# Time-step (dt) projection with packed high and low weight halves, and rebalanced engine work in the last output rows

A Trainium2 kernel in Tile, reviewed for correctness before it was run.

## The reference

~~~python
import jax, jax.numpy as jnp
from jax import lax
import numpy as np
D_MODEL = 2048
BATCH = 1
SEQ = 512
DEPTH = 1
CHUNK = 64
D_SSM = D_MODEL
SSM_HEAD_DIM = 64
SSM_HEADS = D_SSM // SSM_HEAD_DIM
SSM_GROUPS = 8
HEADS_PER_GROUP = SSM_HEADS // SSM_GROUPS
D_STATE = 128
SSM_CONV = 4
D_XBC = D_SSM + 2 * SSM_GROUPS * D_STATE
NORM_GROUPS = 8
D_CONV = D_MODEL
CONV_GROUPS = 32
CONFORMER_KERNEL = 31
D_MIX = D_SSM + D_CONV
SPLITS = [D_SSM, D_SSM + D_XBC, D_SSM + D_XBC + SSM_HEADS,
          D_SSM + D_XBC + SSM_HEADS + D_CONV, D_SSM + D_XBC + SSM_HEADS + 2 * D_CONV]
D_IN = D_SSM + D_XBC + SSM_HEADS + 3 * D_CONV
EPS = 1e-5
kernel_name = "hybrid_ssd_conformer_conv_trunk"
def rmsnorm(x, w):
    xf = x.astype(jnp.float32)
    y = xf * lax.rsqrt(jnp.mean(xf * xf, axis=-1, keepdims=True) + EPS)
    return (y * w.astype(jnp.float32)).astype(x.dtype)
def causal_depthwise_conv(x, w, b):
    k, c = w.shape
    y = lax.conv_general_dilated(x, w[:, None, :].astype(x.dtype), window_strides=(1,),
                                 padding=[(k - 1, 0)], dimension_numbers=('NWC', 'WIO', 'NWC'),
                                 feature_group_count=c)
    return y + b.astype(x.dtype)
def ssd_chunked(x, dt, a, bmat, cmat):
    b, l, h, p = x.shape
    g, n = bmat.shape[-2:]
    r = h // g
    c = l // CHUNK
    q = CHUNK
    xf = x.astype(jnp.float32)
    xdt = (xf * dt[..., None]).reshape(b, c, q, g, r, p)
    adt = jnp.moveaxis((dt * a).reshape(b, c, q, g, r), 2, -1)
    a_cs = jnp.cumsum(adt, axis=-1)
    bc = bmat.astype(jnp.float32).reshape(b, c, q, g, n)
    cc = cmat.astype(jnp.float32).reshape(b, c, q, g, n)
    causal = jnp.tril(jnp.ones((q, q), dtype=bool))
    seg = a_cs[..., :, None] - a_cs[..., None, :]
    decay = jnp.exp(jnp.where(causal, seg, -jnp.inf))
    cb = jnp.einsum('bclgn,bcsgn->bcgls', cc, bc)
    y_diag = jnp.einsum('bcgls,bcgrls,bcsgrp->bclgrp', cb, decay, xdt)
    decay_states = jnp.exp(a_cs[..., -1:] - a_cs)
    states = jnp.einsum('bcsgn,bcgrs,bcsgrp->bcgrpn', bc, decay_states, xdt)
    chunk_decay = jnp.exp(a_cs[..., -1])
    def step(carry, inp):
        st, dec = inp
        return carry * dec[..., None, None] + st, carry
    init = jnp.zeros((b, g, r, p, n), jnp.float32)
    _, prev = lax.scan(step, init, (jnp.moveaxis(states, 1, 0), jnp.moveaxis(chunk_decay, 1, 0)))
    prev = jnp.moveaxis(prev, 0, 1)
    y_off = jnp.einsum('bclgn,bcgrpn,bcgrl->bclgrp', cc, prev, jnp.exp(a_cs))
    return (y_diag + y_off).reshape(b, l, h, p)
def hybrid_layer(h, norm_w, w_in, ssm_conv_w, ssm_conv_b, dt_bias, a_log, d_skip, ssm_norm_w,
                 conf_conv_w, conf_conv_b, ln_w, ln_b, w_out):
    b, l, _ = h.shape
    u = rmsnorm(h, norm_w)
    proj = jnp.einsum('bld,de->ble', u, w_in.astype(u.dtype))
    z, xbc, dt_raw, cv, ca, cg = jnp.split(proj, SPLITS, axis=-1)
    xbc = jax.nn.silu(causal_depthwise_conv(xbc, ssm_conv_w, ssm_conv_b))
    xs, bm, cm = jnp.split(xbc, [D_SSM, D_SSM + SSM_GROUPS * D_STATE], axis=-1)
    dt = jax.nn.softplus(dt_raw.astype(jnp.float32) + dt_bias.astype(jnp.float32))
    a = -jnp.exp(a_log.astype(jnp.float32))
    xh = xs.reshape(b, l, SSM_HEADS, SSM_HEAD_DIM)
    y = ssd_chunked(xh, dt, a, bm.reshape(b, l, SSM_GROUPS, D_STATE),
                    cm.reshape(b, l, SSM_GROUPS, D_STATE))
    y = y + d_skip.astype(jnp.float32)[:, None] * xh.astype(jnp.float32)
    yz = (y.reshape(b, l, D_SSM) * jax.nn.silu(z.astype(jnp.float32))).reshape(b, l, NORM_GROUPS, -1)
    yz = yz * lax.rsqrt(jnp.mean(yz * yz, axis=-1, keepdims=True) + EPS)
    y_ssd = yz.reshape(b, l, D_SSM) * ssm_norm_w.astype(jnp.float32)
    glu = cv * jax.nn.sigmoid(ca)
    cc = causal_depthwise_conv(glu, conf_conv_w, conf_conv_b).astype(jnp.float32)
    mu = jnp.mean(cc, axis=-1, keepdims=True)
    var = jnp.mean(jnp.square(cc - mu), axis=-1, keepdims=True)
    cc = (cc - mu) * lax.rsqrt(var + EPS) * ln_w.astype(jnp.float32) + ln_b.astype(jnp.float32)
    y_conv = jax.nn.silu(cc) * jax.nn.silu(cg.astype(jnp.float32))
    mixed = jnp.concatenate([y_ssd, y_conv], axis=-1).astype(h.dtype)
    return h + jnp.einsum('ble,ed->bld', mixed, w_out.astype(h.dtype))
def setup_inputs(seed: int = 0) -> dict:
    key = jax.random.key(seed)
    ks = jax.random.split(key, 16)
    f32 = jnp.float32
    x = jax.random.normal(ks[0], (BATCH, SEQ, D_MODEL), f32)
    norm_w = 1.0 + 0.02 * jax.random.normal(ks[1], (DEPTH, D_MODEL), f32)
    w_in = jax.random.normal(ks[2], (DEPTH, D_MODEL, D_IN), f32) * D_MODEL ** -0.5
    ssm_conv_w = jax.random.normal(ks[3], (DEPTH, SSM_CONV, D_XBC), f32) * SSM_CONV ** -0.5
    ssm_conv_b = 0.02 * jax.random.normal(ks[4], (DEPTH, D_XBC), f32)
    dt0 = jnp.exp(jax.random.uniform(ks[5], (DEPTH, SSM_HEADS), f32,
                                     minval=float(np.log(1e-3)), maxval=float(np.log(1e-1))))
    dt_bias = dt0 + jnp.log(-jnp.expm1(-dt0))
    a_log = jnp.log(jax.random.uniform(ks[6], (DEPTH, SSM_HEADS), f32, minval=1.0, maxval=16.0))
    d_skip = 1.0 + 0.02 * jax.random.normal(ks[7], (DEPTH, SSM_HEADS), f32)
    ssm_norm_w = 1.0 + 0.02 * jax.random.normal(ks[8], (DEPTH, D_SSM), f32)
    conf_conv_w = jax.random.normal(ks[9], (DEPTH, CONFORMER_KERNEL, D_CONV), f32) * CONFORMER_KERNEL ** -0.5
    conf_conv_b = 0.02 * jax.random.normal(ks[10], (DEPTH, D_CONV), f32)
    ln_w = 1.0 + 0.02 * jax.random.normal(ks[11], (DEPTH, D_CONV), f32)
    ln_b = 0.02 * jax.random.normal(ks[12], (DEPTH, D_CONV), f32)
    w_out = jax.random.normal(ks[13], (DEPTH, D_MIX, D_MODEL), f32) * D_MIX ** -0.5
    final_norm_w = 1.0 + 0.02 * jax.random.normal(ks[14], (D_MODEL,), f32)
    return {"x": x, "norm_w": norm_w, "w_in": w_in, "ssm_conv_w": ssm_conv_w,
            "ssm_conv_b": ssm_conv_b, "dt_bias": dt_bias, "a_log": a_log, "d_skip": d_skip,
            "ssm_norm_w": ssm_norm_w, "conf_conv_w": conf_conv_w, "conf_conv_b": conf_conv_b,
            "ln_w": ln_w, "ln_b": ln_b, "w_out": w_out, "final_norm_w": final_norm_w}
def reference(x, norm_w, w_in, ssm_conv_w, ssm_conv_b, dt_bias, a_log, d_skip, ssm_norm_w,
              conf_conv_w, conf_conv_b, ln_w, ln_b, w_out, final_norm_w):
    h = x
    for i in range(DEPTH):
        h = hybrid_layer(h, norm_w[i], w_in[i], ssm_conv_w[i], ssm_conv_b[i], dt_bias[i], a_log[i],
                         d_skip[i], ssm_norm_w[i], conf_conv_w[i], conf_conv_b[i], ln_w[i], ln_b[i],
                         w_out[i])
    return rmsnorm(h, final_norm_w)
_first_inputs = setup_inputs
def setup_inputs(seed=0):
    import zlib
    import numpy as np
    out = dict(_first_inputs(seed))
    spreads = {}
    factors = {'norm_w': 2.997,
     'ssm_conv_b': 18.008,
     'd_skip': 61.928,
     'ssm_norm_w': 36.374,
     'conf_conv_b': 6.899,
     'ln_w': 25.572,
     'ln_b': 25.147,
     'final_norm_w': 7.792}
    for name, (base, spread) in spreads.items():
        noise = np.random.default_rng([zlib.crc32(name.encode()), seed]).standard_normal(out[name].shape)
        drawn = base * np.exp(spread * noise) if base else spread * noise
        out[name] = __import__('jax').numpy.asarray(drawn.astype(out[name].dtype))
    for name, factor in factors.items():
        out[name] = (out[name] * factor).astype(out[name].dtype)
    return out
_narrow_inputs = setup_inputs
def setup_inputs(seed=0):
    out = dict(_narrow_inputs(seed))
    wider = {'d_skip': 8.96, 'ssm_norm_w': 4.63, 'ln_w': 4.61, 'ln_b': 4.64, 'final_norm_w': 3.14}
    for name, times in wider.items():
        mean = out[name].mean()
        out[name] = (mean + times * (out[name] - mean)).astype(out[name].dtype)
    return out
_drawn_inputs = setup_inputs
def setup_inputs(seed=0):
    import zlib
    import numpy as np
    out = dict(_drawn_inputs(seed))
    spreads = {}
    factors = {}
    for name, (base, spread) in spreads.items():
        noise = np.random.default_rng([zlib.crc32(name.encode()), seed]).standard_normal(out[name].shape)
        drawn = base * np.exp(spread * noise) if base else spread * noise
        out[name] = __import__('jax').numpy.asarray(drawn.astype(out[name].dtype))
    for name, factor in factors.items():
        out[name] = (out[name] * factor).astype(out[name].dtype)
    return out
~~~

## The kernel before

This version passed the check below.

Parts that the change does not touch are left out, as marked.

~~~python
import heapq
from contextlib import contextmanager
import numpy as np
import concourse.bass as bass
import concourse.tile as tile
from concourse import mybir
from concourse.masks import make_identity
from concourse._compat import with_exitstack
F32 = mybir.dt.float32
F16 = mybir.dt.float16
BF16 = mybir.dt.bfloat16
I32 = mybir.dt.int32
U16 = mybir.dt.uint16
AF = mybir.ActivationFunctionType
ALU = mybir.AluOpType
PSUM = bass.MemoryType.PSUM
DRAM = bass.MemoryType.DRAM
P = 128
S = 512
D = 2048
KT = D // P
TT = S // P
NH = 32
NG = 8
HG = NH // NG
GC = D // NG
KC = 31
EPS = 1e-5
PAIRS = (3, 3, 3, 3, 3, 1, 0, 0)
FORMS_AT = 5
TWO = ((), (3, 4, 5), (6, 7, 8))
LAG = {"pe": {"dve": 196.0, "act": 170.0, "pool": 240.0, "sp": 200.0},
# ... lines 33 to 36 left out
START_NS = 20000.0
N_WARM = 10
PIECES = 4
COLD_NS = 9000.0
CHUNKS = (((0, 1024, True), (1024, 1536, True), (1536, 2048, False)), ((0, 1024, True), (1024, 2048, True)),
          ((0, 2048, True),))
H = S // 2
ORDER = (0, 1, 2, 3)
N_PLAIN = 2
OWN = (0, 1)
OUT = ((2, (0, 2, 1, 3, 4, 5, 6, 7)), (0, (2, 3, 4, 5, 6, 7)), (1, (2, 3, 4, 5, 6, 7)), (3, (2, 3, 4, 5, 6, 7)))
LAST = (0, 1)
FIRST_SQUARES = 22
N_LAST = len(LAST)
SEVEN = (("q1", "m11", 0), ("q6", "s2", 5), ("q7", "s3", 4), ("q5", "s1", 3), ("q2", "m12", 2), ("q4", "m22", 6), ("q3", "s4", 1))
CORE = ("q1", "q6", "q7", "q5")
BANKS = (("q1", "pp"), ("q6", "ps"), ("q7", "pp"), ("q5", "ps"), ("q2", "pp"), ("q4", "ps"), ("q3", "pst"), ("q8", "pk"))
SSD_ROOM = {2: (("x0", 2), ("x0", 2), ("x1", 2)), 3: (("x1", 2), ("bT", 1), ("cT", 1))}
FORM_ROOM = ((("m", 2), ("m", 2), ("cumb", 1)), (("more", 1), ("mu", 1), ("prev", 2)), (("glu", 4),) * 3, (("glu", 4), ("xdt", 2), ("bt16", 1)))
U_FORMS = (("s1", "lo", (("m", 2, 4), ("m", 2, 4))), ("s2", "lo", (("x0", 2, 4), ("x0", 2, 4))), ("s3", "lo", (("x1", 2, 4), ("x1", 2, 4))),
           ("s4", "lo", (("bT", 1, 4), ("cT", 1, 4))), ("s1", "hi", (("cumb", 1, 4), ("more", 1, 4))),
           ("s2", "hi", (("prev", 2, 2), ("prev", 2, 2), ("xdt", 2, 2), ("xdt", 2, 2))), ("s3", "hi", (("z", 1, 8),)), ("s4", "hi", (("y", 1, 8),)))
U_FROM = {"s1": ("m22", "m21", ALU.subtract), "s2": ("m11", "s1", ALU.add), "s3": ("m11", "m21", ALU.subtract), "s4": ("m12", "s2", ALU.subtract)}
PART = {"m11": (0, 0), "m21": (0, 1), "m12": (1, 0), "m22": (1, 1)}
ALONE, SUMMED = ("q1", "q2", "q3"), ("q6", "q7", "q5", "q4")
N_SINGLE = 4
N_PARTS = 2
CUTS = ((((0, 1024),), ((1024, 2048),)), (((0, 512), (512, 1024)), ((1024, 1536), (1536, 2048))))
LN_AT = (6, 8, 9, 11, 14)
SSD_NS = 5500.0
AHEAD_NS = 4000.0
SLACK_NS = 4000.0
class Split:
    def __init__(self, hi, lo, inv):
        self.hi, self.lo, self.inv = hi, lo, inv
    def cols(self, a, b):
        return self.hi[:, a:b], self.lo[:, a:b]
class Op:
    def __init__(self, index, engine, call, cost, moved):
        self.index, self.engine, self.call, self.cost, self.moved = index, engine, call, cost, moved
        self.preds, self.succs, self.due, self.begin, self.end, self.left, self.ready = {}, [], None, 0.0, 0.0, 0, 0.0
        self.banks, self.main, self.port = [], False, False
    def length(self):
        return self.cost if self.moved is None else self.cost + 2500.0 + self.moved / 360.0
# ... lines 81 to 83 left out
class Room:
    def __init__(self, whole=False):
        self.writes, self.reads, self.ops, self.whole = [], [], [], whole
        self.sums, self.singles, self.held = None, [], {}
# ... lines 88 to 93 left out
class Program:
    def __init__(self):
        self.ops, self.rooms, self.tags, self.pe_ns, self.shift, self.slack = [], {}, {}, START_NS, 0.0, 0.0
    def tile(self, pool, tag, bufs, x, whole):
        assert x.tensor.name not in self.rooms
        room = self.rooms[x.tensor.name] = Room(whole)
        self.tags.setdefault((pool, tag), (bufs, []))[1].append(room)
    def add(self, engine, call, cost, moved, outs, ins, start, stop):
# ... lines 102 to 105 left out
        for x in ins:
            room = self.rooms.get(x.tensor.name)
            if room is None:
                continue
            lo, hi = room.extent(x)
            for a, b, w in room.writes:
                if a < hi and lo < b:
                    op.after(w, lag(w))
            room.reads.append((lo, hi, op))
            room.ops.append(op)
            if room.whole and engine in ("act", "dve"):
                op.banks.append(room)
        for x in outs:
            room = self.rooms.get(x.tensor.name)
            if room is None:
                continue
# ... lines 122 to 175 left out
    def times(self):
# ... lines 177 to 193 left out
        while n < len(self.ops):
            best = None
            for e, (waiting, now) in queues.items():
                while waiting and waiting[0][0] <= free[e]:
                    op = heapq.heappop(waiting)[2]
                    heapq.heappush(now, (op.due, op.index, op))
# ... lines 200 to 204 left out
            if not now:
                while waiting and waiting[0][0] <= t:
                    op = heapq.heappop(waiting)[2]
                    heapq.heappush(now, (op.due, op.index, op))
# ... lines 209 to 286 left out
class Pool:
    def __init__(self, program, pool, name, bufs, whole):
        self.program, self.pool, self.name, self.bufs, self.whole = program, pool, name, bufs, whole
    def tile(self, shape, dtype, name, bufs=None):
        x = self.pool.tile(shape, dtype, name=name, **({"bufs": bufs} if bufs else {}))
        self.program.tile(self.name, name, bufs or self.bufs, x, self.whole)
        return x
class Kernel:
# ... lines 295 to 314 left out
    def pool(self, name, bufs, **kw):
        pool = self.ctx.enter_context(self.tc.tile_pool(name=name, bufs=bufs, **kw))
# ... lines 317 to 320 left out
    def small(self, name, n=1, dtype=F32):
        return self.tiny.tile([P, n], dtype, name=name)
    def th(self):
        return self.wk.tile([P, S], F32, name="th", bufs=3)
# ... lines 325 to 333 left out
    def rsqrt1(self, x):
# ... lines 335 to 342 left out
        return a
    def total(self, x):
        self.n_totals += 1
        ps = self.pk_tile[:, self.n_totals - 1:self.n_totals]
        self.nc.tensor.matmul(ps, self.ones16, x.bitcast(BF16)[:, 1:2], start=True, stop=True)
        return ps
    def scales(self, m, bound=0, keep=None):
        g = self.nc.gpsimd
        e = self.small("sc_e", 1, I32)
# ... lines 352 to 356 left out
        return sc.bitcast(F32), inv.bitcast(F32)
    def low(self, lo, x, sc, hi):
        self.v.scalar_tensor_tensor(lo, x, sc, hi, op0=ALU.mult, op1=ALU.subtract)
    def mm(self, out, pairs):
        n = len(pairs)
        for i, (l, r) in enumerate(pairs):
            for j, (a, b) in enumerate(((l[0], r[0]), (l[0], r[1]), (l[1], r[0]))):
                self.nc.tensor.matmul(out, a, b, start=(i == 0 and j == 0), stop=(i == n - 1 and j == 2))
    def ut(self, k, a=0, b=S):
        return self.u[0][:, k, a:b], self.u[1][:, k, a:b]
    def load(self, it):
        it["raw"] = []
        for ap in it["w"]:
            w = self.raw.tile([P, 2048], F32, name="raw")[:, :ap.shape[1]]
            self.nc.sync.dma_start(w, ap)
            it["raw"].append(w)
    def prepare(self, it, pieces=1, bound=0):
# ... lines 374 to 376 left out
        for k, w in enumerate(it["raw"]):
            hi = self.wsp.tile([P, 2048], F16, name="w_h", bufs=4)[:, :w.shape[1]]
# ... lines 379 to 385 left out
        for w, hi in zip(it["raw"], his):
            lo = self.wsp.tile([P, 2048], F16, name="w_l", bufs=4)[:, :w.shape[1]]
# ... lines 388 to 392 left out
        it["parts"] = [Split(hi, lo, it["inv"]) for hi, lo in zip(his, los)]
    def undo(self, it, *factors, name="inv"):
        got = []
        for i, f in enumerate(factors):
# ... lines 397 to 400 left out
    def undo_taps(self, it, w, factor, name, load=False):
        x = self.small("inv_t")
        self.nc.gpsimd.tensor_scalar(x, it["inv"], self.u_inv, factor, op0=ALU.mult, op1=ALU.mult)
        t = self.wk.tile([P, w.shape[-1]], F32, name=name, bufs=4)
# ... lines 405 to 414 left out
    def split_u(self, early=False):
        self.u_forms = {}
        if early:
            rooms = [self.mix.tile([P, 4 * S], F16, name=f"mix{x}{i}") for i in (2, 3) for x in "hl"]
            for _ in range(2):
                both = self.ccp.tile([P, 4 * S], F32, name="cc").bitcast(F16)
                rooms += [both[:, :4 * S], both[:, 4 * S:]]
        for part in ("lo", "hi"):
            for f in ("s1", "s2", "s3", "s4"):
# ... lines 424 to 428 left out
                for n, (tag, bufs, _) in enumerate(tags):
                    shape = {"z": [P, TT, GC], "y": [P, TT, GC]}.get(tag, [P, GC if per == 2 else S])
                    t = self.wk.tile(shape, F32, name=tag, **({} if tag in "zy" else {"bufs": bufs}))
# ... lines 432 to 443 left out
    def prepare_pair(self, it):
        self.prepare(it, bound=1)
        sums = [self.wsp.tile([P, 2048], F16, name="w_h", bufs=4) for _ in range(2)]
        room = self.wtp.tile([P, 2, 4, H], F32, name="wt").rearrange("p k b n -> p (k b n)").bitcast(F16)
# ... lines 448 to 455 left out
    def project_pair(self, it):
        whole = [self.pp.tile([P, S], F32, name="pp") for _ in range(2)]
        if it.get("early"):
            rest = [self.pst.tile([P, S], F32, name="pst"), self.pp.tile([P, S], F32, name="pp")]
        else:
            rest = [self.ps.tile([P, S], F32, name="ps") for _ in range(2)]
# ... lines 462 to 476 left out
    def take_pair(self, *takes):
        def take(it):
            v, half = self.v, lambda x, h: x[:, h * H:(h + 1) * H]
            (b0, b1), (r0, r1) = it["whole"], it["rest"]
            x, y = self.th(), self.wk.tile([P, S], F32, name="glu", bufs=4)
# ... lines 482 to 492 left out
    def constants(self):
        nc, t, c = self.nc, self.t, self.const
        self.pk_tile, self.n_totals = self.pk.tile([P, 512], F32, name="pk"), 0
        self.kept, self.n_cols = c.tile([P, 128], F32, name="kept"), 0
        self.ones, self.ident = (c.tile([P, P], F32, name=name) for name in ("ones", "ident"))
        with self.program.first(3):
            make_identity(nc, self.ident)
            warm = c.tile([P, 1], F32, name="warm")
# ... lines 501 to 503 left out
        self.ones16 = c.tile([P, P], BF16, name="ones16")
        nc.vector.memset(self.ones16, 1.0)
        self.tri = self.wk.tile([P, GC], F32, name="xdt", bufs=2)[:, :P]
# ... lines 507 to 509 left out
        self.mask = c.tile([P, P], F32, name="mask")
# ... lines 511 to 513 left out
    def constant(self, name, shape, eng):
        x = self.const.tile(shape, F32, name="c_" + name)
        eng.dma_start(x, self.t[name])
        return x
    def more_constants(self):
        nc = self.nc
        load = lambda name, shape: self.constant(name, shape, nc.gpsimd)
        rows = self.const.tile([P, 3, NH], F32, name="rows")
# ... lines 522 to 529 left out
    def squares_of(self, w, name):
        c = self.const
        j, s = c.tile([P, KT], F32, name=name + "_j"), c.tile([P, 1], F32, name=name + "_q")
        self.nc.scalar.activation(j, w, AF.Square, accum_out=s)
        return s
    def norm_scale(self, w, total, bound, name):
        sc, inv = self.scales(total, bound, name)
        ws = self.const.tile([P, KT], F32, name=name + "_w")
        self.nc.gpsimd.tensor_scalar_mul(ws, w, sc)
        return ws, inv
    def input_norm(self):
        nc, v, H = self.nc, self.v, S // 2
        self.u = [self.big.tile([P, KT, S], F16, name=f"big{i}") for i in range(2)]
        ss = self.const.tile([P, TT, 3], F32, name="ss")
        diag = self.wk.tile([P, TT, P], F32, name="m", bufs=2)
        half = lambda q: slice(q * D // 2, (q + 1) * D // 2)
        xs = []
        with self.program.first(2):
            for i in range(TT):
                x = self.ccp.tile([P, D], F32, name="cc")
# ... lines 550 to 564 left out
        def norm(i, x):
            junk = self.mix.tile([P, D], F16, name=f"mixh{i}").bitcast(BF16)
            cuts = CHUNKS[min(i, 2)]
            for q, (a, b, on_act) in enumerate(cuts):
                to = ss[:, i, q:q + 1]
                if on_act:
                    nc.scalar.activation(junk[:, a:b], x[:, a:b], AF.Square, accum_out=to)
                else:
                    v.scalar_tensor_tensor(junk[:, a:b], x[:, a:b], 1.0, x[:, a:b], op0=ALU.mult, op1=ALU.mult,
                                           accum_out=to)
            if i == 0:
                ps = self.pst.tile([P, S], F32, name="pst")
                for n in range(N_WARM):
                    nc.tensor.matmul(ps, self.ones16, junk[:, :S], start=True, stop=True)
            ms = EPS
            for q in range(len(cuts)):
                part, ms = ms, self.small("msq")
                v.tensor_scalar(ms, ss[:, i, q:q + 1], 1.0 / D, part, op0=ALU.mult, op1=ALU.add)
            v.tensor_scalar_mul(diag[:, i, :], self.ident, self.rsqrt1(ms))
# ... lines 584 to 590 left out
        banks = [pool.tile([P, S], F32, name=name) for pool, name in pools]
        it["ps"] = self.pp.tile([P, S], F32, name="pp")
# ... lines 593 to 596 left out
        def turn(n):
            if n < steps:
                h, k = divmod(n, KT)
                for i in range(2):
                    nc.tensor.matmul(place(n)[:, i * P:(i + 1) * P], xs[2 * h + i][:, k * P:(k + 1) * P],
                                     diag[:, 2 * h + i, :], start=True, stop=True)
        for n in range(room):
            turn(n)
        for n in range(steps):
            h, k = divmod(n, KT)
            hi, lo = self.ut(k, h * H, (h + 1) * H)
            nc.scalar.activation(hi, place(n), AF.Copy, scale=self.norm_ws[:, k:k + 1])
            self.low(lo, place(n), self.norm_ws[:, k:k + 1], hi)
            if n % 2:
                turn(n + room - 1)
                turn(n + room)
            self.project_tile(it, k, h * H, (h + 1) * H)
    def project_tile(self, it, k, lo=0, hi=S):
        l, r = it["parts"][0].cols(k * P, (k + 1) * P), self.ut(k, lo, hi)
        for j, (a, b) in enumerate(((l[0], r[0]), (l[1], r[0]), (l[0], r[1]))):
            self.nc.tensor.matmul(it["ps"][:, lo:hi], a, b, start=(k == 0 and j == 0), stop=(k == KT - 1 and j == 2))
    def project(self, it):
        it["ps"] = self.pp.tile([P, S], F32, name="pp")
        for k in range(KT):
            self.project_tile(it, k)
    def project_dt(self, it):
        it["ps"] = self.pp.tile([P, S], F32, name="pp")
        w = it["parts"][0]
        for i in range(TT):
            self.mm(it["ps"][:, i * NH:(i + 1) * NH],
                    [(self.ut(k, i * P, (i + 1) * P), w.cols(k * NH, (k + 1) * NH)) for k in range(KT)])
    def project_z(self, it):
        it["ps"] = [self.pp.tile([P, S], F32, name="pp") for _ in range(2)]
        for i in range(TT):
            self.mm(it["ps"][i // 2][:, (i % 2) * GC:(i % 2 + 1) * GC],
                    [(self.ut(k, i * P, (i + 1) * P), it["parts"][k // 8].cols((k % 8) * GC, (k % 8 + 1) * GC))
                     for k in range(KT)])
    def take_dt(self, it):
        nc, c, v = self.nc, self.const, self.v
        sh = [P, TT, NH]
        bc = lambda row: row.unsqueeze(1).broadcast_to(sh)
        flat = lambda x: x.rearrange("p t h -> p (t h)")
        room = self.wk.tile([P, 8, TT, NH], F32, name="z")
        raw, ex, q, w2, acc, dt, adt = (room[:, i] for i in range(7))
        psv = it["ps"][:, :TT * NH].rearrange("p (t h) -> p t h", t=TT)
        v.scalar_tensor_tensor(raw, psv, self.undo(it, 1.0)[0], bc(self.dt_bias), op0=ALU.mult, op1=ALU.add)
        nc.scalar.activation(ex, raw, AF.Abs)
        nc.scalar.activation(ex, ex, AF.Exp, scale=-1.0)
        got, ssq = [], self.squares_of(self.snw, "snw")
        ea = self.a_log
        nc.scalar.activation(ea, self.a_log, AF.Exp)
        v.tensor_scalar_add(q, ex, 2.0)
# ... lines 649 to 656 left out
        v.tensor_tensor(acc, acc, q, op=ALU.mult)
        v.scalar_tensor_tensor(dt, raw, 0.0, acc, op0=ALU.max, op1=ALU.add)
        v.scalar_tensor_tensor(adt, dt, -1.0, bc(ea), op0=ALU.mult, op1=ALU.mult)
        def sums():
            pc = self.ps.tile([P, S], F32, name="ps")
            nc.tensor.matmul(pc[:, 0:P], self.tri, flat(adt), start=True, stop=True)
            nc.tensor.matmul(pc[:, P:2 * P], self.ones, flat(adt), start=True, stop=True)
            got.append(pc)
            got.append(self.total(ssq))
        sums()
        T = lambda name: c.tile(sh, F32, name=name)
# ... lines 668 to 670 left out
        self.dth, self.dcd, self.expa, self.dtot = T("dth"), T("dcd"), T("expa"), T("dtot")
        v.tensor_tensor(raw, tot, self.cum, op=ALU.subtract)
        nc.scalar.activation(raw, raw, AF.Exp)
        nc.scalar.activation(ex, self.cum, AF.Exp)
        nc.scalar.activation(self.dtot, tot, AF.Exp)
        v.tensor_scalar_mul(self.dth, dt, 0.5)
        self.dh = self.d_skip
        v.tensor_scalar_mul(self.dh, self.d_skip, 0.5)
        v.scalar_tensor_tensor(self.dcd, dt, 0.25, raw, op0=ALU.mult, op1=ALU.mult)
        v.tensor_scalar_mul(self.expa, ex, 0.5)
        self.y_scale, self.y_inv = self.scales(got[1], 6, "snw")
        for m in self.mixed[:4]:
            m.inv = self.y_inv
        self.half_lnb = c.tile([P, KT], F32, name="half_lnb")
        v.tensor_scalar_mul(self.half_lnb, self.ln_b, 0.5)
        def turn():
            pt = self.ps.tile([P, S], F32, name="ps")
            for i in range(TT):
                nc.tensor.transpose(pt[:NH, i * P:(i + 1) * P], self.cum[:, i, :], self.ident)
            got.append(pt)
        turn()
        ct = self.th()[:NH]
        v.tensor_copy(ct, got[2][:NH])
        self.cum_rows = self.dram.tile([NH, S], F32, name="cum_rows")
        nc.sync.dma_start(self.cum_rows, ct)
    def conv4(self, name, ct):
        def take(it):
            nc, v, ps = self.nc, self.v, it["ps"]
            taps = self.undo_taps(it, self.conv4_w[:, ct, :], 1.0, "taps4")
            acc = self.wk.tile([P, S], F32, name=name, bufs=2 if name[0] == "x" else 1)
# ... lines 701 to 706 left out
            if name[0] != "x":
                v.scalar_tensor_tensor(acc, th, 1.0, acc, op0=ALU.add, op1=ALU.mult)
                self.group[name] = acc
                if name == "bT":
                    self.group["bt"] = self.wk.tile([P, 2, 3 * P], U16, name="bt16")
# ... lines 712 to 714 left out
            self.group[name] = self.wk.tile([P, S], F32, name=name, bufs=2).bitcast(U16).rearrange("p (k n) -> p k n", k=2)
            self.turned(th, acc, self.group[name])
        return take
    def turned(self, x, room, to):
        half = room.bitcast(U16)
        self.nc.scalar.copy(half.rearrange("p (k n) -> p k n", k=2), x.bitcast(U16).rearrange("p (n k) -> p k n", k=2))
        self.nc.sync.dma_start(to.rearrange("p k (b t) -> p (k b) t", t=P), half, transpose=True)
    def take_z(self, g):
        def take(it):
            z = self.wk.tile([P, TT, GC], F32, name="z")
# ... lines 725 to 736 left out
    def take_cv(self, ct):
        def take(it):
            nc, v = self.nc, self.v
            if ct % 4 == 0:
                self.cc.append(self.ccp.tile([P, 4 * S], F32, name="cc"))
            taps = self.undo_taps(it, self.t["conf_w"][ct], 0.5, "taps31", load=True)
            gl = self.wk.tile([P, S], F32, name="glu", bufs=4)
# ... lines 744 to 749 left out
            if ct == 0:
                self.lnsum = self.wk.tile([P, S], F32, name="mu")
# ... lines 752 to 757 left out
    def ssd(self, g):
# ... lines 759 to 761 left out
        y = wk.tile([P, TT, GC], F32, name="y")
# ... lines 763 to 767 left out
        def rows(c):
            r = wk.tile([P, HG, P], F32, name="cumb", bufs=1)
# ... lines 770 to 776 left out
        def first(c):
            pt = self.ps.tile([P, S], F32, name="ps")
            nc.tensor.matmul(pt[:, 3 * P:], bT[:, cs(c)], cT[:, cs(c)], start=True, stop=True)
            st["pt"] = pt
        def after_first(c):
            pt, m = st["pt"], wk.tile([P, HG, P], F32, name="m", bufs=2)
# ... lines 783 to 789 left out
            st["xdt"] = xdt = wk.tile([P, GC], F32, name="xdt", bufs=2)
            yc = y[:, c, :]
            v.tensor_tensor(v4(xdt), v4(yc), hb(self.dth[:, c, hs]), op=ALU.mult)
            cb = wk.tile([P, GC], F32, name="yo")[:, :P]
            v.tensor_tensor(cb, pt[:, 3 * P:], self.mask, op=ALU.mult)
            if c < TT - 1:
                st["xdd"] = xdd = wk.tile([P, GC], F32, name="xdd")
                for _, hh, hc in heads:
                    nc.scalar.activation(xdd[:, hc], yc[:, hc], AF.Copy, scale=self.dcd[:, c, hh:hh + 1])
                st["bt"] = bt = wk.tile([P, P], F32, name="btok")
# ... lines 800 to 804 left out
        def second(c):
            st["py"] = py = self.ps.tile([P, S], F32, name="ps")
            if c < TT - 1:
                st["pn"] = pn = self.ps.tile([P, S], F32, name="ps")
# ... lines 809 to 814 left out
        def after_second(c):
            py = st["py"]
            if c < TT - 1:
                nxt = wk.tile([P, GC], F32, name="prev", bufs=2)
# ... lines 819 to 825 left out
            if c > 0:
                yo = wk.tile([P, GC], F32, name="yo")
# ... lines 828 to 834 left out
            junk = wk.tile([P, GC], F32, name="yo").bitcast(BF16)
# ... lines 836 to 849 left out
        weight = wk.tile([P, GC], F32, name="xdd")
# ... lines 851 to 868 left out
    def center(self, part):
        nc, v, late = self.nc, self.v, self.program.loose
        if part == 0:
            ps = self.pst.tile([P, S], F32, name="pst")
            nc.tensor.matmul(ps, self.ones, self.lnsum, start=True, stop=True)
            self.mu = self.wk.tile([P, S], F32, name="mu")
            with late():
                nc.scalar.activation(self.mu, ps, AF.Copy, scale=1.0 / D)
            self.sq = self.wk.tile([P, S], F32, name="glu", bufs=4)
        acc = self.sq
        for ct in range(4 * part, 4 * part + 4):
            c = self.cc_tile(ct)
            v.tensor_tensor(c, c, self.mu, op=ALU.subtract)
            sq = acc if ct == 0 else self.wk.tile([P, S], F32, name="glu", bufs=4)
# ... lines 883 to 886 left out
    def normalize(self):
        nc, v = self.nc, self.v
        vps = self.pst.tile([P, S], F32, name="pst")
# ... lines 890 to 892 left out
        self.rstd = self.rsqrt(self.wk.tile([P, S], F32, name="mu"), ms, self.th())
    def take_cg(self, ct):
        def take(it):
# ... lines 896 to 901 left out
            lv = wk.tile([P, S], F32, name="glu", bufs=4)
# ... lines 903 to 908 left out
            junk = wk.tile([P, S], F32, name="glu", bufs=4).bitcast(BF16)[:, :S]
# ... lines 910 to 920 left out
    def split_conv(self, p):
# ... lines 922 to 930 left out
        if p == 0:
            hi = wk.tile([P, 4 * S], F16, name="z")
            lo = wk.tile([P, 4 * S], F16, name="y")
        else:
            both = self.ccp.tile([P, 4 * S], F32, name="cc").bitcast(F16)
# ... lines 936 to 949 left out
    def form_room(self, tag, bufs):
        if tag == "prev" or tag == "xdt":
            return [self.wk.tile([P, GC], F32, name=tag, bufs=bufs).bitcast(F16) for _ in range(2)]
        if tag == "bt16":
            return (self.wk.tile([P, 2, 3 * P], U16, name=tag).rearrange("p k n -> p (k n)").bitcast(F16)[:, :S],
                    self.wk.tile([P, GC], F32, name="xdd").bitcast(F16))
        f = self.wk.tile([P, S], F32, name=tag, bufs=bufs).bitcast(F16)
# ... lines 957 to 962 left out
    def split_ssd(self, p):
# ... lines 964 to 969 left out
        a, b, c = wk.tile([P, S], F32, name="m", bufs=2), wk.tile([P, S], F32, name="m", bufs=2), wk.tile([P, S], F32, name="cumb", bufs=1)
        def combine(to, room, x, y, op):
            v.tensor_tensor(view(to), hi[x], hi[y], op=op)
            v.tensor_tensor(view(room), lo[x], lo[y], op=op)
            v.tensor_tensor(to, to, room, op=ALU.add)
        def add(to, x, y, op):
            v.tensor_tensor(view(to), hi[x], view(y), op=op)
            v.tensor_tensor(view(to), view(to), lo[x], op=ALU.add)
# ... lines 978 to 999 left out
    def sum_squares(self, d, n, on_act):
        def take(it):
            if n == 0:
                self.w_sums = self.col(8)
            w = self.raw.tile([P, 2048], F32, name="raw")
# ... lines 1005 to 1027 left out
    def prepare_plain(self, d, joint):
        def prepare(it):
# ... lines 1030 to 1032 left out
            hi, lo = self.wsp.tile([P, 2048], F16, name="w_h", bufs=4), self.wsp.tile([P, 2048], F16, name="w_l", bufs=4)
# ... lines 1034 to 1037 left out
    def prepare_seven(self, d):
        def prepare(it):
# ... lines 1040 to 1042 left out
            t = self.wtp.tile([P, 2, 4, H], F32, name="wt")
# ... lines 1044 to 1049 left out
            for k in range(2):
                hi = self.wsp.tile([P, 2048], F16, name="w_h", bufs=4)
# ... lines 1052 to 1055 left out
            los = [self.wsp.tile([P, 2048], F16, name="w_l", bufs=4) for _ in range(2)]
# ... lines 1057 to 1062 left out
    def sums(self, d):
        if d not in self.banks:
            pools = {"pp": self.pp, "ps": self.ps, "pst": self.pst, "pk": self.pk}
            self.banks[d] = {n: pools[tag].tile([P, S], F32, name=tag) for n, tag in BANKS}
# ... lines 1067 to 1076 left out
    def project_seven(self, d, p, last, closes):
# ... lines 1078 to 1084 left out
        return go
    def project_joint(self, d, p, closes, ends):
        def go(it):
            for e, h, name in ((0, 0, "q2"), (0, 1, "q4"), (1, 0, "q3"), (1, 1, "q8")):
# ... lines 1089 to 1094 left out
    def project_own(self, d, p):
        def go(it):
            if p == 0:
# ... lines 1098 to 1100 left out
                for i in range(TT):
                    pool, name = ((self.pp, "pp"), (self.ps, "ps"))[i % 2]
                    self.plain.append(pool.tile([P, S], F32, name=name))
# ... lines 1104 to 1106 left out
    def take_own(self, d):
# ... lines 1108 to 1112 left out
        return take
    def out_tile(self, ps, it, p, i, start=True, stop=True, first=0):
        m, w, n = self.mixed[p], it["parts"][0], ps.shape[1]
        at = lambda k: k // 2 * TT * GC + i * GC + k % 2 * P
# ... lines 1117 to 1122 left out
    def take_core(self, d):
        def take(it):
            v, q = self.v, self.sums(d)
            inv, tn = self.joint_scale(d)[1], lambda x: x.rearrange("p (t n) -> p t n", t=2)
            if d not in self.minus:
                self.minus[d] = self.col()
                v.tensor_scalar_mul(self.minus[d], inv, -1.0)
            def add(h, e, x, by):
                to = self.corner(d, h, e)
                v.scalar_tensor_tensor(to, tn(x), by, to, op0=ALU.mult, op1=ALU.add)
            q1, a, b = (self.th() for _ in range(3))
            self.nc.scalar.copy(q1, q["q1"])
            v.tensor_tensor(a, q["q6"], q1, op=ALU.subtract)
            add(0, 0, q1, inv)
            v.tensor_tensor(b, a, q["q7"], op=ALU.subtract)
            add(1, 0, b, self.minus[d])
            v.tensor_tensor(a, a, q["q5"], op=ALU.subtract)
            v.tensor_tensor(b, b, q["q5"], op=ALU.subtract)
            add(0, 1, a, inv)
            add(1, 1, b, inv)
        return take
    def take_corners(self, d):
        def take(it):
            v, q, inv = self.v, self.sums(d), self.joint_scale(d)[1]
            for name, h, e in (("q2", 0, 0), ("q4", 1, 0), ("q3", 0, 1), ("q8", 1, 1)):
                if name in self.begun[d]:
                    to = self.corner(d, h, e)
                    v.scalar_tensor_tensor(to, q[name].rearrange("p (t n) -> p t n", t=2), inv, to, op0=ALU.mult, op1=ALU.add)
            if d == 3:
                return
            if not self.complete:
                self.fw = self.ccp.tile([P, D], F32, name="cc")
                self.nc.sync.dma_start(self.fw, self.t["final_norm_w"].partition_broadcast(P))
            self.complete.append(d)
            for i in range(TT):
                row = self.row(i)[:, d * S:(d + 1) * S]
                self.square(row, self.oss[:, i, d:d + 1])
                v.tensor_tensor(row, row, self.fw[:, d * S:(d + 1) * S], op=ALU.mult)
            if len(self.complete) == 3:
                self.part = self.const.tile([P, TT], F32, name="part")
                v.tensor_tensor(self.part, self.oss[:, :, 0], self.oss[:, :, 1], op=ALU.add)
                v.tensor_tensor(self.part, self.part, self.oss[:, :, 2], op=ALU.add)
                v.tensor_scalar(self.part, self.part, 1.0 / D, EPS, op0=ALU.mult, op1=ALU.add)
        return take
    def project_last(self, it):
        d, its, sc = 3, list(zip(self.items[-N_LAST:], LAST)), self.own_scale(3)
        for i in range(TT):
            for n, (x, p) in enumerate(its):
                ends = n == N_LAST - 1
                parts = N_PARTS if i == TT - 1 and ends else 1
                w = S // parts
                for q in range(parts):
                    pool, name = ((self.pp, "pp"), (self.ps, "ps"))[(n + q) % 2]
                    ps = pool.tile([P, S], F32, name=name)[:, :w]
                    self.out_tile(ps, x, p, i, first=q * w)
                    row = self.row(i)[:, d * S + q * w:d * S + (q + 1) * w]
                    self.v.scalar_tensor_tensor(row, ps, sc, row, op0=ALU.mult, op1=ALU.add)
                    if ends:
                        self.square(row, self.oss[:, i, d + q:d + q + 1])
            self.finish(i, parts)
    def square(self, x, to):
        junk = self.wk.tile([P, GC], F32, name="yo").bitcast(BF16)[:, :x.shape[1]]
        self.nc.scalar.activation(junk, x, AF.Square, accum_out=to)
    def start_output(self):
        nc = self.nc
        self.acc = [self.big.tile([P, 2, D], F32, name=f"big{i}") for i in range(2)]
        for cols in (slice(0, S), slice(S, D)):
            for i in range(TT):
                nc.sync.dma_start(self.row(i)[:, cols], self.t["x"][i * P:(i + 1) * P, cols])
        self.oss = self.const.tile([P, TT, 5], F32, name="oss")
    def row(self, i):
        return self.acc[i // 2][:, i % 2, :]
    def finish(self, i, parts):
        nc, v, row = self.nc, self.v, self.row(i)
        nc.gpsimd.tensor_tensor(row[:, 3 * S:], row[:, 3 * S:], self.fw[:, 3 * S:], op=ALU.mult)
        ms = self.part[:, i:i + 1]
        for q in range(parts):
            part, ms = ms, self.small("msq")
            v.tensor_scalar(ms, self.oss[:, i, 3 + q:4 + q], 1.0 / D, part, op0=ALU.mult, op1=ALU.add)
        r = self.rsqrt1(ms)
        out = self.out[i * P:(i + 1) * P, :]
        for a, b in CUTS[i == TT - 1][0]:
            nc.scalar.activation(row[:, a:b], row[:, a:b], AF.Copy, scale=r)
            nc.scalar.dma_start(out[:, a:b], row[:, a:b])
        for a, b in CUTS[i == TT - 1][1]:
            v.tensor_scalar_mul(row[:, a:b], row[:, a:b], r)
            nc.sync.dma_start(out[:, a:b], row[:, a:b])
    def plan(self):
        t, items, self.later = self.t, [], []
        def add(w, pe, *takes):
            items.append({"w": w, "pe": pe, "takes": list(takes)})
        blk = lambda i: [t["w_blk"][i]]
        def two(a, b, *takes):
            add(blk(a) + blk(b), self.project_pair, self.take_pair(*takes))
            items[-1]["prep"] = self.prepare_pair
            items[-1]["early"] = True
        def pair(ct):
            if ct in early:
                two(48 + ct, 32 + ct, self.take_ca, self.take_cv(ct))
                return len(items) - 1
            add(blk(48 + ct), self.project, self.take_ca)
            if ct == 0:
                add([t["w_dt"]], self.project_dt, self.take_dt)
            add(blk(32 + ct), self.project, self.take_cv(ct))
            return len(items) - 1
        ct0 = 0
        for g, pairs in enumerate(PAIRS):
            early = TWO[g] if g < len(TWO) else ()
            todo = list(range(ct0, ct0 + pairs))
            ct0 += pairs
            while len(todo) > len(early) + 1:
                last = pair(todo.pop(0))
            for j, (name, i) in enumerate((("x0", 2 * g), ("x1", 2 * g + 1), ("bT", 16 + g), ("cT", 24 + g))):
                if todo and (j == 0 or len(todo) >= 4 - j):
                    last = pair(todo.pop(0))
                if name[0] in early:
                    if j % 2 == 0:
                        other = ("x1", 2 * g + 1) if j == 0 else ("cT", 24 + g)
                        two(i, other[1], self.conv4(name, i), self.conv4(*other))
                elif not (name == "cT" and "b" in early):
                    add(blk(i), self.project, self.conv4(name, i))
            add([t["w_z"][g, 0], t["w_z"][g, 1]], self.project_z, self.take_z(g))
        items[FORMS_AT]["takes"].append(lambda it: self.split_u(True))
        for part in range(4):
            items[last + LN_AT[part]]["takes"].append(lambda it, part=part: self.center(part))
        items[last + LN_AT[4]]["takes"].append(lambda it: self.normalize())
        squares = [(d, n) for d in ORDER for n in range(8)]
        for i in range(24):
            items[FIRST_SQUARES + i * (len(items) - FIRST_SQUARES - 1) // 24]["takes"].append(self.sum_squares(*squares.pop(0), True))
        n = len(items)
        for ct in range(N_SINGLE):
            add(blk(64 + ct), self.project, self.take_cg(ct))
        items[n]["takes"].append(lambda it: self.split_u())
        for ct in range(N_SINGLE, KT, 2):
            add(blk(64 + ct) + blk(65 + ct), self.project_pair, self.take_pair(self.take_cg(ct), self.take_cg(ct + 1)))
            items[-1]["prep"] = self.prepare_pair
        for it in items[n:n + 8]:
            it["takes"].append(self.sum_squares(*squares.pop(0), True))
        for p in sorted(SSD_ROOM):
            items[-1]["takes"].append(lambda it, p=p: self.split_ssd(p))
        items[-1]["takes"].append(lambda it: self.conv_scale())
        conv = [lambda it, p=p: self.split_conv(p) for p in range(4)]
        def out(d, p, prep, pe, *takes):
            add([self.weights(d, p)], pe, *takes)
            items[-1]["prep"] = prep
            if conv:
                items[-1]["takes"].append(conv.pop(0))
        for d in OWN:
            for p in range(N_PLAIN):
                out(d, p, self.prepare_plain(d, False), self.project_own(d, p), *([self.take_own(d)] if p == N_PLAIN - 1 else []))
        for d, ps in OUT:
            seven, plain = max(p for p in ps if p >= N_PLAIN), max((p for p in ps if p < N_PLAIN), default=None)
            for p in ps:
# ... lines 1276 to 1278 left out
                if p < N_PLAIN:
                    out(d, p, self.prepare_plain(d, True), self.project_joint(d, p, closes, p == plain), *takes)
                else:
                    out(d, p, self.prepare_seven(d), self.project_seven(d, p, p == seven, closes), *takes)
        for p in LAST:
            out(3, p, self.prepare_plain(3, False), self.project_last if p == LAST[-1] else lambda it: None)
        self.items = items
    def run(self):
# ... lines 1287 to 1290 left out
        for i in range(4):
            self.mixed[i] = Split(self.mix.tile([P, 4 * S], F16, name=f"mixh{i}"),
                                  self.mix.tile([P, 4 * S], F16, name=f"mixl{i}"), None)
        self.conv_sums = self.const.tile([P, 4, 4], F32, name="conv_sums")
# ... lines 1295 to 1302 left out
        E = mybir.EngineType
# ... lines 1304 to 1339 left out
def kernel(**inputs):
# ... lines 1341 to 1345 left out
    for name, arr in lay.items():
        arrays[f"in_{name}"] = arr
        aps[name] = nc.dram_tensor(f"in_{name}", arr.shape, mybir.dt.from_np(arr.dtype), kind="ExternalInput").ap()
    out = nc.dram_tensor("out", (S, D), F32, kind="ExternalOutput").ap()
# ... lines 1350 to 1354 left out
~~~

## The change

The dt projection streams its high and low weight halves side by side, so each high activation tile needs one 64-column matmul, followed by a 32-column matmul for the low activation tile. All four token blocks form a single accumulation group in one PSUM bank, and `take_dt` adds the two column halves while undoing the scale. At the tail, the last row block moves one square sum and more of the final scaling to VectorE, and its four stores alternate between the scalar and sync queues to shorten the end of the kernel.

~~~diff
--- before.py
+++ after.py
@@ -60,9 +60,9 @@
 PART = {"m11": (0, 0), "m21": (0, 1), "m12": (1, 0), "m22": (1, 1)}
 ALONE, SUMMED = ("q1", "q2", "q3"), ("q6", "q7", "q5", "q4")
 N_SINGLE = 4
 N_PARTS = 2
-CUTS = ((((0, 1024),), ((1024, 2048),)), (((0, 512), (512, 1024)), ((1024, 1536), (1536, 2048))))
+CUTS = (((0, 1024, True), (1024, 2048, False)), ((0, 512, True), (512, 1024, False), (1536, 2048, False), (1024, 1536, False)))
 LN_AT = (6, 8, 9, 11, 14)
 SSD_NS = 5500.0
 AHEAD_NS = 4000.0
 SLACK_NS = 4000.0
@@ -620,12 +620,25 @@
         for k in range(KT):
             self.project_tile(it, k)
     def project_dt(self, it):
         it["ps"] = self.pp.tile([P, S], F32, name="pp")
-        w = it["parts"][0]
+        w = it["both"]
         for i in range(TT):
-            self.mm(it["ps"][:, i * NH:(i + 1) * NH],
-                    [(self.ut(k, i * P, (i + 1) * P), w.cols(k * NH, (k + 1) * NH)) for k in range(KT)])
+            to = it["ps"][:, i * 2 * NH:(i + 1) * 2 * NH]
+            for k in range(KT):
+                hi, lo = self.ut(k, i * P, (i + 1) * P)
+                self.nc.tensor.matmul(to, hi, w[:, k, :], start=i == 0 and k == 0, stop=False)
+                self.nc.tensor.matmul(to[:, :NH], lo, w[:, k, :NH], start=False, stop=i == TT - 1 and k == KT - 1)
+    def prepare_dt(self, it):
+        (w,) = it["raw"]
+        both = self.wsp.tile([P, 2048], F16, name="w_h", bufs=4)[:, :KT * 2 * NH]
+        s = self.small("sq0")
+        self.nc.scalar.activation(both.bitcast(BF16)[:, :KT * NH], w, AF.Square, accum_out=s)
+        it["sc"], it["inv"] = self.scales(self.total(s))
+        it["both"] = both.rearrange("p (k n) -> p k n", k=KT)
+        wk = w.rearrange("p (k n) -> p k n", k=KT)
+        self.nc.scalar.activation(it["both"][:, :, :NH], wk, AF.Copy, scale=it["sc"])
+        self.low(it["both"][:, :, NH:], wk, it["sc"], it["both"][:, :, :NH])
     def project_z(self, it):
         it["ps"] = [self.pp.tile([P, S], F32, name="pp") for _ in range(2)]
         for i in range(TT):
             self.mm(it["ps"][i // 2][:, (i % 2) * GC:(i % 2 + 1) * GC],
@@ -637,10 +650,12 @@
         bc = lambda row: row.unsqueeze(1).broadcast_to(sh)
         flat = lambda x: x.rearrange("p t h -> p (t h)")
         room = self.wk.tile([P, 8, TT, NH], F32, name="z")
         raw, ex, q, w2, acc, dt, adt = (room[:, i] for i in range(7))
-        psv = it["ps"][:, :TT * NH].rearrange("p (t h) -> p t h", t=TT)
-        v.scalar_tensor_tensor(raw, psv, self.undo(it, 1.0)[0], bc(self.dt_bias), op0=ALU.mult, op1=ALU.add)
+        psv = it["ps"][:, :TT * 2 * NH].rearrange("p (t q h) -> p t q h", t=TT, q=2)
+        by = self.undo(it, 1.0)[0]
+        v.scalar_tensor_tensor(raw, psv[:, :, 0], by, bc(self.dt_bias), op0=ALU.mult, op1=ALU.add)
+        v.scalar_tensor_tensor(raw, psv[:, :, 1], by, raw, op0=ALU.mult, op1=ALU.add)
         nc.scalar.activation(ex, raw, AF.Abs)
         nc.scalar.activation(ex, ex, AF.Exp, scale=-1.0)
         got, ssq = [], self.squares_of(self.snw, "snw")
         ea = self.a_log
@@ -1176,10 +1191,14 @@
                     ps = pool.tile([P, S], F32, name=name)[:, :w]
                     self.out_tile(ps, x, p, i, first=q * w)
                     row = self.row(i)[:, d * S + q * w:d * S + (q + 1) * w]
                     self.v.scalar_tensor_tensor(row, ps, sc, row, op0=ALU.mult, op1=ALU.add)
-                    if ends:
-                        self.square(row, self.oss[:, i, d + q:d + q + 1])
+                    to = self.oss[:, i, d + q:d + q + 1]
+                    if ends and q == N_PARTS - 1:
+                        junk = self.wk.tile([P, GC], F32, name="yo").bitcast(BF16)[:, :w]
+                        self.v.scalar_tensor_tensor(junk, row, 1.0, row, op0=ALU.mult, op1=ALU.mult, accum_out=to)
+                    elif ends:
+                        self.square(row, to)
             self.finish(i, parts)
     def square(self, x, to):
         junk = self.wk.tile([P, GC], F32, name="yo").bitcast(BF16)[:, :x.shape[1]]
         self.nc.scalar.activation(junk, x, AF.Square, accum_out=to)
@@ -1200,14 +1219,14 @@
             part, ms = ms, self.small("msq")
             v.tensor_scalar(ms, self.oss[:, i, 3 + q:4 + q], 1.0 / D, part, op0=ALU.mult, op1=ALU.add)
         r = self.rsqrt1(ms)
         out = self.out[i * P:(i + 1) * P, :]
-        for a, b in CUTS[i == TT - 1][0]:
-            nc.scalar.activation(row[:, a:b], row[:, a:b], AF.Copy, scale=r)
-            nc.scalar.dma_start(out[:, a:b], row[:, a:b])
-        for a, b in CUTS[i == TT - 1][1]:
-            v.tensor_scalar_mul(row[:, a:b], row[:, a:b], r)
-            nc.sync.dma_start(out[:, a:b], row[:, a:b])
+        for n, (a, b, on_act) in enumerate(CUTS[i == TT - 1]):
+            if on_act:
+                nc.scalar.activation(row[:, a:b], row[:, a:b], AF.Copy, scale=r)
+            else:
+                v.tensor_scalar_mul(row[:, a:b], row[:, a:b], r)
+            (nc.scalar if n % 2 == 0 else nc.sync).dma_start(out[:, a:b], row[:, a:b])
     def plan(self):
         t, items, self.later = self.t, [], []
         def add(w, pe, *takes):
             items.append({"w": w, "pe": pe, "takes": list(takes)})
@@ -1222,8 +1241,9 @@
                 return len(items) - 1
             add(blk(48 + ct), self.project, self.take_ca)
             if ct == 0:
                 add([t["w_dt"]], self.project_dt, self.take_dt)
+                items[-1]["prep"] = self.prepare_dt
             add(blk(32 + ct), self.project, self.take_cv(ct))
             return len(items) - 1
         ct0 = 0
         for g, pairs in enumerate(PAIRS):
~~~

## The check

The check is the build for the chip, then a run in the instruction-level simulator with its race detector on. The run must end, and the outputs must be finite and agree with the reference within bounds. The ways it can end:

A. it passes
B. a data race: two accesses to the same memory (SBUF, PSUM or DRAM) that nothing orders, a PSUM bank conflict among them
C. a semaphore race: a wait that different increments can meet, or an increment or clear that is not ordered with a wait and can change what the wait sees
D. deadlock or hang: instructions wait on each other for ever, whether the build finds the cycle, the simulator stops, or the run times out
E. NaN or inf turns up in an output or on the way
F. wrong values: finite, but they differ from the reference by more than the check allows
G. a read of memory that was never written or still holds another tile's data, or an access out of bounds
H. the build refuses the kernel: no space, an operand or instruction that the hardware rules do not allow, or a check of the builder such as low-precision accumulation
I. the chip stops the program with an error

## The review, before the run

**PSUM bank of `project_dt` (most at risk).** The old code opened one group per token block. The new code has one `start=i == 0 and k == 0` for 128 matmuls.
- Block i uses fp32 columns 64i to 64i+63, so 256 of the bank's 512 columns are used.
- The Trainium skill's PSUM page says a start clears the written bits of the whole 2 KiB bank over the quadrants written. The output covers 128 partitions, so all four quadrants are cleared.
- For i = 1, 2, 3 the k = 0 matmul on `hi` finds clear bits in its 64 columns and overwrites. The following `to[:, :NH]` matmul finds set bits and adds. No stale value and no NaN enters, provided the i = 0, k = 0 matmul runs first.

That order depends on the kernel's own `Program`, which reorders ops before Tile sees them. The body of `add` that uses `room.sums` and `room.singles` is hidden. Two things support it:
- The old per-block groups shared a bank and needed ordering even where their columns were disjoint.
- The Winograd banks, viewed as `"p (t n) -> p t n"`, hold two token ranges that appear to accumulate across several `p`. That works only if no second start lands in the bank while a range is still open.

Only the last matmul carries `stop`. The same page says that flag has no hardware effect. A group check in the builder or simulator would see one start and one stop in the bank.

**Layout.** `both` is 16·2·32 = 1024 fp16 columns of a 2048-column `w_h` tile, viewed as [P, 16, 64]. Columns 0–31 of each k are high and 32–63 are low. The moving slices `w[:, k, :]` and `w[:, k, :NH]` are contiguous. `psv` splits 256 columns as (t=4, q=2, h=32), which matches `i * 2 * NH`. The sum is hi·hi + lo·hi in q=0 and hi·lo in q=1, the same three products as `mm`.

**`prepare_dt`.** The Square junk takes 512 bf16 columns of `both`. ACT then overwrites the high parts and `low` fills the rest, so all 1024 columns are written before use. `low` reads the high parts, which orders DVE after ACT. Scale and inverse come from `scales(self.total(s))` with the default bound, so `undo` still finds `it["inv"]`. One `w_l` tile fewer is allocated and no large tag is added.

**`take_dt`.** Two DVE instructions each read one PSUM operand. The second is in place on `raw` with matching [P, 4, 32] shapes. Both follow the PE writes through tracked dependencies.

**Dispatch.** `items[-1]["prep"] = self.prepare_dt` follows the dt `add` directly. The hidden `run` must honour `prep` for item 1. If it called `self.prepare` there, `it["both"]` would be missing while the kernel is built. Pair items already use the key with a one-argument method.

**Square on DVE.** `ends and q == N_PARTS - 1` holds only for i = 3, q = 1, because the other blocks have parts = 1. Then w = 256, and the junk is 256 of 512 bf16 columns of a `yo` tile. The sum goes to `oss[:, 3, 4]`, inside the 5 columns, and `finish` reads indices 3 and 4. The same `scalar_tensor_tensor` form with `accum_out` is already used in `norm`. The GpSimd multiply on `row[:, 3 * S:]` is a tracked write after that read.

**Final cuts.** Blocks 0–2 keep 0–1024 on ACT and 1024–2048 on DVE, with the same queues as before. Block 3 covers 0–512, 512–1024, 1536–2048 and 1024–1536, with no gap or overlap. The scalar queue's store of 1536–2048 now waits for DVE, and Tile supplies that semaphore. DVE needs nothing from ACT behind that store, so there is no cycle.

**Numerics.** The products are the same and accumulate in fp32; the final square uses fp32 arithmetic with bf16 junk.

**Least trust:** the single start in `project_dt`, through the scheduler's handling of non-overlapping columns in one group.

A 0.83, B 0.02, C 0.01, D 0.03, E 0.02, F 0.03, G 0.02, H 0.03, I 0.01

Forecast: A

## The result

The version passed the check. It also gave the right result on a Trainium2 chip.

## Which parts matter

Each of these was run through the same check:

- the change without its part at lines 1180 to 1181 (from `if ends:`) of the kernel before: passed the check

## Why

**One start for four blocks.** `start=i == 0 and k == 0` is true for one of the 128 matmuls in `project_dt` (4 blocks, 16 values of k, two each). The Trainium skill's PSUM page says a start clears the written bits of the whole 2 KiB bank in the quadrants it writes. The output spans 128 partitions, so all four quadrants are cleared.

Block i owns fp32 columns 64i to 64i+63, and the last ends at column 255 of 512. For blocks 1 to 3, the k = 0 matmul on `hi` finds clear bits in its 64 columns and overwrites. The matmul on `to[:, :NH]` then finds set bits and adds. Later k only add.

This needs the start matmul to go first in the bank. The source order has that. On the chip, in a later block the first `hi` and first `lo` matmul could swap without harm to the sums, because each column is overwritten where its bit is clear and added to where it is set. The kernel's `Program` may reorder operations, and the part of `add` that links accumulation groups is left out. The pass says the order came out usable, not which statement keeps it.

Small slips that would have broken it (not run):
- `start=k == 0` on the `lo` matmul as well clears the bank after the block's first `hi` matmul. The `lo` product replaces hi·hi in 32 columns, and the next k replaces the first hi·lo product in the other 32.
- A per-block start with k as the outer loop lets block 1's start clear block 0's bits, so block 0 loses its k = 0 term.
- No start at all adds onto whatever the bank's previous user left where bits are set.

A per-block start and stop with i still outermost would be harmless, because in source order each block finishes before the next begins.

**Columns agree from end to end.** `prepare_dt` writes high halves to `[:, :, :NH]` and low halves to `[:, :, NH:]`. `project_dt` writes 64 columns per block, and `take_dt` reads `"p (t q h) -> p t q h"` with q = 2. Keeping the old `"p (t h) -> p t h"` view over 128 columns would have taken block 0's low half for token block 1: wrong, finite values (not run). The products are the three that `mm` formed. They are now summed partly by VectorE, one PSUM operand per instruction.

**Scratch inside the weight tile.** The Square writes 512 bf16 columns of `both`, crossing into places where `low` later writes on VectorE. The scale comes from that Square through `self.total(s)`, and `low` also reads the high halves that ScalarE writes afterwards. Both orders follow from data.

**Last block's square.** `ends and q == N_PARTS - 1` holds only for i = 3, q = 1, and fills `oss[:, 3, 4]`, which `finish` reads. The run with this part left out also passed, so correctness does not hang on it in either direction.

**Final cuts.** Block 3's four ranges tile 0 to 2048 once. The scalar queue's second store, of 1536 to 2048, comes after the VectorE multiply of that range in code order. Nothing later in that loop runs on ScalarE, so nothing in the loop waits behind that store on that engine.

The evidence does not separate the dt change from the new cuts: neither was removed on its own.

## On a chip

The result was also right on a Trainium2 chip, so the single start and the new store order held there too. A simulator pass alone would leave open how the silicon's written bits behave; by the PSUM page they are kept per 32-partition quadrant and column, and a matmul over all 128 partitions, as here, writes every quadrant whole. How often the chip run was repeated is not shown.

## The review in hindsight

The forecast was right. The deciding step was to follow the written bits column by column: the start clears the whole bank, "the k = 0 matmul on `hi` finds clear bits in its 64 columns and overwrites", and the narrower matmul then adds. The second good step was to match `psv` against `i * 2 * NH` and the weight view, which closes another source of wrong values.

The support for matmul order is partly inference. The point about the Winograd banks rests on how they "appear to accumulate", since the bodies that would show it are left out. The review marked this as the place of least trust, which fits.

One small check is missing. The use of the `sq0` tag from `self.small("sq0")` was not traced. It did no harm.

## What to carry to other kernels

When several accumulation regions are merged under one start in a PSUM bank, list for each column range which matmul touches it first, and check that the start comes before all of them and that no later start lands in the bank while a region is still open. On trn2 the start clears bits for the whole bank in the written quadrants, so also check that every region lies in the quadrants that the start writes and that the regions' columns are disjoint. When a packed layout changes, follow one index through the writer of the weights, the output slice and the reader's rearrange.
